# A change to a kernel

A Trainium2 kernel in Tile for eight cores. Each change is traced through the code before it is run; then its result is given, and at the end why.

## The inputs

From the reference program:

~~~python
D_MODEL = 1024
BATCH = 1
SEQ = 256
DEPTH = 1
CHUNK = 64
N_META = 16
CONV_CH = D_MODEL
CONV_WIDTH = 31
FOX_HEADS = 16
FOX_HEAD_DIM = 64
FOX_WIDTH = FOX_HEADS * FOX_HEAD_DIM
Q_BLOCK = 128
N_EXPERTS = 32
TOP_K = 4
D_EXPERT = D_MODEL
SWIGLU_ALPHA = 1.702
SWIGLU_LIMIT = 7.0
MOE_BLOCK = 256
RMS_EPS = 1e-5
LN_EPS = 1e-5
FORGET_BIAS_INIT = 3.0
OFF_GLU = 0
OFF_Q = OFF_GLU + 2 * CONV_CH
OFF_K = OFF_Q + FOX_WIDTH
OFF_V = OFF_K + FOX_WIDTH
OFF_F = OFF_V + FOX_WIDTH
OFF_GA = OFF_F + FOX_HEADS
OFF_GB = OFF_GA + D_MODEL
IN_COLS = OFF_GB + D_MODEL
kernel_name = 'hybrid_conv_fox_moe_streaming_block'
_drawn_inputs = setup_float32
def setup_float32(seed: int = 0) -> dict:
    key = jax.random.key(0)
    ks = jax.random.split(key, 24)
    f32 = jnp.float32
    nrm = lambda k, shape, s: jax.random.normal(k, shape, f32) * s
    b_in = nrm(ks[4], (DEPTH, IN_COLS), 0.02).at[:, OFF_F:OFF_GA].add(FORGET_BIAS_INIT)
    return {
        'x': nrm(ks[0], (BATCH, SEQ, D_MODEL), 1.0),
        'meta_tokens': nrm(ks[1], (N_META, D_MODEL), 1.0),
        'attn_norm_g': 1.0 + nrm(ks[2], (DEPTH, D_MODEL), 0.05),
        'w_in': nrm(ks[3], (DEPTH, D_MODEL, IN_COLS), D_MODEL ** -0.5),
        'b_in': b_in,
        'conv_w': nrm(ks[5], (DEPTH, CONV_WIDTH, CONV_CH), CONV_WIDTH ** -0.5),
        'conv_b': nrm(ks[6], (DEPTH, CONV_CH), 0.02),
        'conv_ln_g': 1.0 + nrm(ks[7], (DEPTH, CONV_CH), 0.05),
        'conv_ln_b': nrm(ks[8], (DEPTH, CONV_CH), 0.02),
        'w_conv_out': nrm(ks[9], (DEPTH, CONV_CH, D_MODEL), CONV_CH ** -0.5),
        'w_attn_out': nrm(ks[10], (DEPTH, FOX_WIDTH, D_MODEL), FOX_WIDTH ** -0.5),
        'w_mix_out': nrm(ks[11], (DEPTH, D_MODEL, D_MODEL), D_MODEL ** -0.5),
        'ffn_norm_g': 1.0 + nrm(ks[12], (DEPTH, D_MODEL), 0.05),
        'router_w': nrm(ks[13], (DEPTH, D_MODEL, N_EXPERTS), D_MODEL ** -0.5),
        'router_b': nrm(ks[14], (DEPTH, N_EXPERTS), 0.01),
        'w_gu': nrm(ks[15], (DEPTH, N_EXPERTS, D_MODEL, 2 * D_EXPERT), D_MODEL ** -0.5),
        'b_gu': nrm(ks[16], (DEPTH, N_EXPERTS, 2 * D_EXPERT), 0.01),
        'w_down': nrm(ks[17], (DEPTH, N_EXPERTS, D_EXPERT, D_MODEL), D_EXPERT ** -0.5),
        'b_down': nrm(ks[18], (DEPTH, N_EXPERTS, D_MODEL), 0.01),
        'final_norm_g': 1.0 + nrm(ks[19], (D_MODEL,), 0.05),
    }
def setup_float32(seed=0):
    import zlib
    import numpy as np
    out = dict(_drawn_inputs(seed))
    spreads = {}
    factors = {'b_gu': 8.0, 'b_down': 8.0}
    for name, (base, spread) in spreads.items():
        noise = np.random.default_rng([zlib.crc32(name.encode()), seed]).standard_normal(out[name].shape)
        drawn = base * np.exp(spread * noise) if base else spread * noise
        out[name] = __import__('jax').numpy.asarray(drawn.astype(out[name].dtype))
    for name, factor in factors.items():
        out[name] = (out[name] * factor).astype(out[name].dtype)
    return out
def setup_inputs():
    return {k: jnp.asarray(v).astype(jnp.bfloat16) for k, v in setup_float32(0).items()}
~~~

## The kernel

This version passes the check below. Parts that the changes do not touch are left out, as marked.

~~~python
import contextlib
import concourse.bass as bass
from concourse import mybir
BF = mybir.dt.bfloat16
F32 = mybir.dt.float32
OP = mybir.AluOpType
AF = mybir.ActivationFunctionType
AXL = mybir.AxisListType
GROUP = [list(range(8))]
AX = ("core_a", "core_b", "hbm")
CAP = 64
NE = 4
def input_shard_spec():
    return {
        "w_gu": (None, AX, None, None),
        "w_down": (None, AX, None, None),
        "b_gu": (None, AX, None),
        "b_down": (None, AX, None),
        "conv_w": (None, None, AX),
        "conv_b": (None, AX),
        "conv_ln_g": (None, AX),
        "conv_ln_b": (None, AX),
# ... lines 23 to 26 left out
def kernel(tc, ins, outs):
# ... lines 28 to 30 left out
    with es:
        const = es.enter_context(tc.tile_pool(name="const", bufs=1))
        wp = es.enter_context(tc.tile_pool(name="wp", bufs=8))
# ... lines 34 to 36 left out
        early = mid.enter_context(tc.tile_pool(name="early", bufs=1))
        xt = early.tile([128, 2, 1024], BF, name="xt")
        mt = early.tile([16, 1024], BF, name="mt")
        weights = [[wp.tile([128, 8, 1024], BF, name="wt") for _ in range(3)]]
# ... lines 41 to 44 left out
        rowa = early.tile([39, 128], BF, name="rowa")
        rowb = early.tile([10, 128], BF, name="rowb")
# ... lines 47 to 50 left out
        wf = early.tile([128, 8, 4], BF, name="wf")
        bf4 = early.tile([4, 1], BF, name="bf4")
        wgrp = {}
        chain = []
        DEPTH = 4
        def sload(out, in_, throttle=True):
            d = nc.sync.dma_start(out=out, in_=in_)
            if throttle and len(chain) >= DEPTH:
                tc.add_manual_dep(d.ins, chain[-DEPTH].ins.name, mybir.DependencyInfo(mybir.DependencyClass.Sync, mybir.DependencyReason.DATA), reason="dma depth")
            chain.append(d)
        def wcols(name, off, throttle=True):
            w = early.tile([128, 8, 128], BF, name="w_" + name, tag="wg", bufs=5)
            for hf in range(2):
                sload(w[:, 4 * hf:4 * hf + 4, :], win[:, 4 * hf:4 * hf + 4, bass.ds(sp_pid * 128 + off, 128)], throttle)
            wgrp[name] = w
# ... lines 66 to 75 left out
        wco = const.tile([128, 8, 128], BF, name="wco")
        wao = const.tile([128, 8, 128], BF, name="wao")
# ... lines 78 to 80 left out
        wmix = const.tile([128, 1024], BF, name="wmix")
# ... lines 82 to 85 left out
        xo = const.tile([128, 256], BF, name="xo")
        for c in range(4):
            smalls.append((xo[32 * c:32 * c + 32, :], ins["x"][0].rearrange("(t r) n -> t r n", t=2)[:, bass.ds(sp_pid * 16, 16), c * 256:c * 256 + 256]))
        fg = const.tile([128, 256], BF, name="fg")
        ng = const.tile([128, 256], BF, name="ng")
        rw = const.tile([128, 8, 32], BF, name="rw")
        rbb = const.tile([32, 32], BF, name="rbb")
        bgg = const.tile([8, NE, 128], BF, name="bgg")
        bgu = const.tile([8, NE, 128], BF, name="bgu")
        bdn = const.tile([NE, 1024], BF, name="bdn")
# ... lines 96 to 102 left out
        def wload(out, in_, throttle):
            sload(out, in_, throttle)
            if smalls and len(chain) % 2:
                o, i = smalls.pop(0)
                nc.sync.dma_start(out=o, in_=i)
        def load_expert(e, tiles, load, k0=0):
            for k in range(k0, 8):
                load(tiles[0][:, k, :], ins["w_gu"][0, e, k * 128:(k + 1) * 128, 0:1024])
            for k in range(8):
                load(tiles[1][:, k, :], ins["w_gu"][0, e, k * 128:(k + 1) * 128, 1024:2048])
            wdv = ins["w_down"][0, e].rearrange("(k p) c -> p k c", p=128)
            for c in range(4):
                for hf in range(2):
                    load(tiles[2][:, 2 * c + hf, :].rearrange("p (k n) -> p k n", k=4), wdv[:, 4 * hf:4 * hf + 4, c * 256:c * 256 + 256])
        for e in range(NE):
            if e > 0:
                weights.append([wp.tile([128, 8, 1024], BF, name="wt") for _ in range(3)])
            load_expert(e, weights[e], lambda o, i: wload(o, i, e < 3), 1 if e == 0 else 0)
        warm = const.tile([128, 2], F32, name="warm")
        nc.vector.memset(warm[:], 0.0)
        ident = const.tile([128, 128], BF, name="ident")
        gp.memset(ident[:], 1.0)
        gp.affine_select(out=ident[:], in_=ident[:], pattern=[[-1, 128]], compare_op=OP.is_equal, fill=0.0, base=0, channel_multiplier=1)
        onesf = const.tile([128, 128], F32, name="onesf")
        nc.vector.memset(onesf[:], 1.0)
        mhalf = const.tile([128, 3], F32, name="mhalf")
        nc.vector.memset(mhalf[:], -0.5)
        identf = const.tile([128, 128], F32, name="identf")
        gp.tensor_copy(identf[:], ident[:])
        cmask = const.tile([128, 128], BF, name="cmask")
        gp.memset(cmask[:], 0.0)
        gp.affine_select(out=cmask[:], in_=cmask[:], pattern=[[-1, 128]], compare_op=OP.is_ge, fill=-1.0e30, base=0, channel_multiplier=1)
        selh = early.tile([4, 2, 128], BF, name="selh")
        msk = early.tile([4, 2], F32, name="msk")
# ... lines 137 to 139 left out
        lnw = const.tile([128, 1], BF, name="lnw")
        gp.memset(lnw[:], 1.0 / 1024)
        ones4 = early.tile([4, 272], F32, name="ones4")
# ... lines 143 to 145 left out
        ps = mid.enter_context(tc.tile_pool(name="ps", bufs=2, space=bass.MemoryType.PSUM))
        BA, BB, BQ, BK, BV, BGA, BGB, CB, LG, LB = range(10)
        ET = mybir.EngineType
        order = tc.manual_schedule(engines={ET.PE, ET.Activation, ET.DVE})
        order.__enter__()
        V, A, T = nc.vector, nc.scalar, nc.tensor
        A.activation(warm[:, 0:1], warm[:, 1:2], AF.Exp)
        pra = ps.tile([128, 39], BF, name="tr")
        T.transpose(pra[:], rowa[:], ident[0:39, 0:39])
        cola = const.tile([128, 8], F32, name="cola")
        V.tensor_copy(cola[:], pra[:, 0:8])
        hcw = early.tile([128, 31], F32, name="hcw")
        V.tensor_scalar(out=hcw[:], in0=pra[:, 8:39], scalar1=0.5, scalar2=None, op0=OP.mult)
        diag = early.tile([128, 31, 128], BF, name="diag")
        def diags(a, b):
            for w in range(a, b):
                V.tensor_scalar(out=diag[:, w, :], in0=ident[:], scalar1=hcw[:, w:w + 1], scalar2=None, op0=OP.mult)
        ssq = early.tile([128, 3], F32, name="ssq")
        gp.memset(ssq[:], 1.0)
        sqj = early.tile([128, 1024], BF, name="sqj")
        sqk = early.tile([128, 1024], BF, name="sqk", tag="dg")
        xnT = early.tile([128, 8, 272], BF, name="xnT")
        diags(0, 10)
        A.activation(sqj[:], xt[:, 0, :], AF.Square, scale=1.0 / 32, accum_out=ssq[:, 0:1])
        for k in range(8):
            pt = ps.tile([128, 272], BF, name="tr" if k % 4 < 2 else "sc")
# ... lines 172 to 179 left out
        V.scalar_tensor_tensor(out=sqk[:], in0=xt[:, 1, :], scalar=1.0 / 1024, in1=xt[:, 1, :], op0=OP.mult, op1=OP.mult, accum_out=ssq[:, 1:2])
        A.activation(sqj[0:16, :], mt[:], AF.Square, scale=1.0 / 32, accum_out=ssq[0:16, 2:3])
        rst = early.tile([128, 3], F32, name="rst")
        V.tensor_scalar(out=ssq[:], in0=ssq[:], scalar1=1e-5, scalar2=None, op0=OP.add)
        gp.tensor_tensor(out=rst[:], in0=ssq[:], in1=mhalf[:, 0:3], op=OP.pow)
        rbc = early.tile([128, 272], F32, name="rbc")
        def mm8(name, lo=0):
            w = wgrp[name]
            p = ps.tile([128, 272], F32, name="mm")
            for k in range(8):
                T.matmul(p[:, 0:272 - lo], w[:, k, :], xnT[:, k, lo:272], start=(k == 0), stop=(k == 7))
            return p
        def scaled(name, p, lo=0):
            o = early.tile([128, 272], F32, name="o_" + name, tag="o", bufs=3)
            V.tensor_tensor(out=o[:, 0:272 - lo], in0=p[:, 0:272 - lo], in1=rbc[:, lo:272], op=OP.mult)
            return o
        pb = mm8("b")
        prow = ps.tile([128, 10], BF, name="tr")
        T.transpose(prow[:], rowb[:], ident[0:10, 0:10])
        diags(10, 14)
        colv = const.tile([128, 10], F32, name="colv")
        V.tensor_copy(colv[:], prow[:])
        half = const.tile([128, 10], F32, name="half")
        V.tensor_scalar(out=half[:], in0=colv[:], scalar1=0.5, scalar2=None, op0=OP.mult)
        dgr = early.tile([128, 272], F32, name="dgr")
        V.tensor_scalar(out=dgr[0:16, 0:16], in0=ident[0:16, 0:16], scalar1=rst[0:16, 2:3], scalar2=None, op0=OP.mult)
# ... lines 206 to 208 left out
        prb = ps.tile([128, 272], F32, name="tr")
# ... lines 210 to 214 left out
        sgb = early.tile([128, 272], F32, name="sgb")
        A.activation(sgb[:], ob[:], AF.Tanh, bias=half[:, BB:BB + 1], scale=0.5)
        oa = scaled("a", pa)
        V.tensor_scalar(out=oa[:], in0=oa[:], scalar1=colv[:, BA:BA + 1], scalar2=None, op0=OP.add)
        glu = early.tile([128, 286], BF, name="glu")
        gp.memset(glu[:, 0:14], 0.0)
        V.scalar_tensor_tensor(out=glu[:, 14:286], in0=sgb[:], scalar=1.0, in1=oa[:], op0=OP.add, op1=OP.mult)
        gp.tensor_copy(wf[:, :, 2:4], wf[:, :, 0:2])
        pf = ps.tile([128, 272], F32, name="mm")
        for k in range(8):
            T.matmul(pf[0:4, :], wf[:, k, :], xnT[:, k, :], start=(k == 0), stop=(k == 7))
        pc = ps.tile([128, 256], F32, name="acc")
# ... lines 227 to 229 left out
        bff = early.tile([4, 1], F32, name="bff")
        gp.tensor_copy(bff[:], bf4[:])
        zf = early.tile([4, 272], F32, name="zf")
        V.tensor_tensor(out=zf[:], in0=pf[0:4, :], in1=rbc[0:4, :], op=OP.mult)
        V.tensor_scalar(out=zf[:], in0=zf[:], scalar1=bff[:], scalar2=None, op0=OP.add)
        za = early.tile([4, 272], F32, name="za")
        A.activation(za[:], zf[:], AF.Abs)
        A.activation(za[:], za[:], AF.Exp, scale=-1.0)
        V.tensor_scalar(out=zf[:], in0=zf[:], scalar1=0.0, scalar2=None, op0=OP.min)
        A.activation(za[:], za[:], AF.Ln, bias=1.0)
        ub = early.tile([128, 256], BF, name="ub")
        V.tensor_scalar(out=ub[:], in0=pc[:], scalar1=colv[:, CB:CB + 1], scalar2=None, op0=OP.add)
        usq = early.tile([128, 256], BF, name="usq")
# ... lines 243 to 245 left out
        pst = ps.tile([128, 4], F32, name="tr")
# ... lines 247 to 250 left out
        stl = early.tile([128, 4], F32, name="stl")
        V.tensor_copy(stl[:], pst[:])
        stall = const.tile([128, 8, 4], F32, name="stall")
        with tc.collective(replica_groups=GROUP, shared_outs=[stall[:]], sems=1, stream="u") as cc:
            (r,) = cc.sems
            n = cc.remote_dma_broadcast_einops(stall[:], stl[:], remote_sem=r, repeat="R p f -> S p R f")
            cc.wait_inc(r, n, acquire=[stall[:]])
        ok = scaled("k", pk)
        u = early.tile([128, 256], F32, name="u")
        kT = early.tile([128, 272], BF, name="kT")
        V.tensor_scalar(out=kT[:], in0=ok[:], scalar1=colv[:, BK:BK + 1], scalar2=None, op0=OP.add)
        pq = mm8("q", lo=16)
        oq = scaled("q", pq, lo=16)
        qT = early.tile([128, 256], BF, name="qT")
        V.tensor_scalar(out=qT[:], in0=oq[:, 0:256], scalar1=colv[:, BQ:BQ + 1], scalar2=None, op0=OP.add)
        V.tensor_tensor(out=za[:], in0=za[:], in1=zf[:], op=OP.subtract)
        cum = zf
        V.tensor_tensor_scan(out=cum[:], data0=ones4[:], data1=za[:], initial=0.0, op0=OP.mult, op1=OP.add)
        chi = early.tile([4, 272], BF, name="chi")
        V.tensor_scalar(out=chi[:], in0=cum[:], scalar1=8.0, scalar2=None, op0=OP.mult)
        clo = za
        V.scalar_tensor_tensor(out=clo[:], in0=cum[:], scalar=8.0, in1=chi[:], op0=OP.mult, op1=OP.subtract)
        V.tensor_scalar(out=clo[:], in0=clo[:], scalar1=msk[:, 1:2], scalar2=None, op0=OP.mult)
        ck = early.tile([4, 272], BF, name="ck")
        V.scalar_tensor_tensor(out=ck[:], in0=chi[:], scalar=msk[:, 0:1], in1=clo[:], op0=OP.mult, op1=OP.add)
        V.tensor_scalar(out=u[:], in0=pc[:], scalar1=colv[:, CB:CB + 1], scalar2=None, op0=OP.add)
        mx = early.tile([128, 4], F32, name="mx")
        sm = early.tile([128, 4], F32, name="sm")
        pT_A = early.tile([128, 2, 256], BF, name="pT_A")
        pT_M = early.tile([16, 2, 256], BF, name="pT_M")
        pT_B = early.tile([128, 2, 128], BF, name="pT_B")
        sps, prs = [], []
        def scores(i):
            qt, h = i // 2, i % 2
            nk = 144 + 128 * qt
            sp = ps.tile([128, 272], F32, name="sc")
# ... lines 287 to 292 left out
            p = early.tile([128, 272], BF, name="P%d" % i)
            A.activation(p[:, 0:nk], sp[:, 0:nk], AF.Exp, bias=mx[:, i:i + 1], scale=0.125, accum_out=sm[:, i:i + 1])
            prs.append(p)
        def normalise(i):
            nk = 144 + 128 * (i // 2)
            p = prs[i]
            V.reciprocal(sm[:, i:i + 1], sm[:, i:i + 1])
            V.tensor_scalar(out=p[:, 0:nk], in0=p[:, 0:nk], scalar1=sm[:, i:i + 1], scalar2=None, op0=OP.mult)
# ... lines 301 to 303 left out
        for i, (lo, n) in enumerate(((0, 16), (16, 128), (144, 128))):
            pv = ps.tile([128, 272], F32, name="mm")
            for k in range(8):
                T.matmul(pv[0:n, 0:128], xnT[:, k, lo:lo + n], wgrp["v"][:, k, :], start=(k == 0), stop=(k == 7))
            v = early.tile([128, 128], BF, name="v%d" % i)
            A.mul(v[0:n, :], pv[0:n, 0:128], rst[0:n, (2, 0, 1)[i]:(2, 0, 1)[i] + 1])
            vt.append(v)
        st = early.tile([128, 4], F32, name="st")
        V.reduce_sum(st[:], stall[:].rearrange("p r s -> p s r"), axis=AXL.X)
        msq = early.tile([128, 2], F32, name="msq")
        V.tensor_tensor(out=msq[:], in0=st[:, 0:2], in1=st[:, 0:2], op=OP.mult)
        V.tensor_tensor(out=msq[:], in0=st[:, 2:4], in1=msq[:], op=OP.subtract)
        rn = early.tile([128, 4], F32, name="rn")
        V.tensor_scalar(out=msq[:], in0=msq[:], scalar1=0.0, scalar2=1e-5, op0=OP.max, op1=OP.add)
# ... lines 318 to 321 left out
        V.scalar_tensor_tensor(out=rn[:, 2:4], in0=st[:, 0:2], scalar=-1.0, in1=rn[:, 0:2], op0=OP.mult, op1=OP.mult)
        dg = early.tile([128, 4, 128], F32, name="dg")
# ... lines 324 to 326 left out
        tA = ps.tile([128, 2, 256], BF, name="tr")
        tM = ps.tile([16, 2, 256], BF, name="tr")
        tB = ps.tile([128, 2, 128], BF, name="mm")
        def ptrans(i):
            qt, h = i // 2, i % 2
            qs = slice(qt * 128, qt * 128 + 128)
            T.transpose(tM[:, h, qs], prs[i][:, 0:16], ident[:])
            T.transpose(tA[:, h, qs], prs[i][:, 16:144], ident[:])
            if qt == 1:
                T.transpose(tB[:, h, :], prs[i][:, 144:272], ident[:])
        ptrans(0)
        ptrans(1)
        plb = ps.tile([128, 2, 256], F32, name="acc")
# ... lines 340 to 342 left out
        V.tensor_tensor(out=u[:], in0=u[:], in1=plb[:, 0, :], op=OP.mult)
        V.tensor_tensor(out=u[:], in0=u[:], in1=plb[:, 1, :], op=OP.add)
        lth = early.tile([128, 256], F32, name="lth", tag="sgb")
        A.activation(lth[:], u[:], AF.Tanh, bias=half[:, LB:LB + 1], scale=half[:, LG:LG + 1])
        z = early.tile([128, 256], F32, name="z")
        V.tensor_scalar(out=z[:], in0=u[:], scalar1=colv[:, LG:LG + 1], scalar2=colv[:, LB:LB + 1], op0=OP.mult, op1=OP.add)
        sl = early.tile([128, 256], BF, name="sl")
        V.scalar_tensor_tensor(out=sl[:], in0=lth[:], scalar=1.0, in1=z[:], op0=OP.add, op1=OP.mult)
        sall = const.tile([128, 8, 256], BF, name="sall")
        aall = const.tile([128, 8, 256], BF, name="aall")
        def agc(dst, src, nm):
            with tc.collective(replica_groups=GROUP, shared_outs=[dst[:]], sems=1, stream=nm) as cc:
                (r,) = cc.sems
                n = cc.remote_dma_broadcast_einops(dst[:], src[:], remote_sem=r, repeat="R p f -> S p R f")
                cc.wait_inc(r, n, acquire=[dst[:]])
        agc(sall, sl, "s")
        ptrans(2)
# ... lines 360 to 363 left out
        po = ps.tile([128, 256], F32, name="acc")
# ... lines 365 to 369 left out
        at = early.tile([128, 256], BF, name="at")
        V.tensor_scalar(out=at[:], in0=po[:], scalar1=colv[:, BV:BV + 1], scalar2=None, op0=OP.add)
        agc(aall, at, "a")
        tg = []
        for i, nm in enumerate(("ga", "gb")):
            og = scaled(nm, mm8(nm, lo=16), lo=16)
            g = const.tile([128, 256], F32, name="t" + nm)
# ... lines 377 to 381 left out
        late = mid.enter_context(tc.tile_pool(name="late", bufs=1, reuse_waits="tile"))
        ps = mid.enter_context(tc.tile_pool(name="ps2", bufs=1, space=bass.MemoryType.PSUM, reuse_waits="tile"))
        ut = late.tile([128, 128], BF, name="ut")
        gp.memset(ut[:], 1.0)
        gp.affine_select(out=ut[:], in_=ut[:], pattern=[[1, 128]], compare_op=OP.is_gt, fill=0.0, base=0, channel_multiplier=-1)
        ones = late.tile([128, 128], BF, name="ones")
        gp.memset(ones[:], 1.0)
        iota = late.tile([128, CAP], F32, name="iota")
        gp.iota(iota[:], pattern=[[1, CAP]], base=1, channel_multiplier=0, allow_small_or_imprecise_dtypes=True)
        b4 = late.tile([128, 4, 32], F32, name="b4")
# ... lines 392 to 395 left out
        sum32 = late.tile([128, 2, 32], BF, name="sum32")
# ... lines 397 to 399 left out
        rwf = late.tile([128, 8, 32], F32, name="rwf")
        gp.tensor_copy(rwf[:], rw[:])
        pA = ps.tile([128, 256], F32, name="b0")
        for k in range(8):
            nc.tensor.matmul(pA[:], wco[:, k, :], sall[:, k, :], start=(k == 0), stop=(k == 7))
        m1 = late.tile([128, 256], F32, name="m1", tag="g")
        nc.vector.scalar_tensor_tensor(out=m1[:], in0=tg[0][:], scalar=1.0, in1=pA[:], op0=OP.add, op1=OP.mult)
        pB = ps.tile([128, 256], F32, name="b1")
        for k in range(8):
            nc.tensor.matmul(pB[:], wao[:, k, :], aall[:, k, :], start=(k == 0), stop=(k == 7))
        m2 = late.tile([128, 256], F32, name="m2", tag="uu")
        nc.vector.scalar_tensor_tensor(out=m2[:], in0=tg[1][:], scalar=1.0, in1=pB[:], op0=OP.add, op1=OP.mult)
        mg = late.tile([128, 256], BF, name="mg")
        nc.vector.scalar_tensor_tensor(out=mg[:], in0=m1[:], scalar=0.5, in1=m2[:], op0=OP.mult, op1=OP.add)
        def a2a(dst, srcs, stream):
            with tc.collective(replica_groups=GROUP, shared_outs=[dst[:]], sems=1, stream=stream) as cc:
                (r,) = cc.sems
                n = 0
                for t in range(2):
                    n += cc.remote_dma_broadcast_einops(dst[:, t, :], srcs[t][:], remote_sem=r, rearrange="R (S p) n -> S (R p) n", sizes={"S": 8})
                cc.wait_inc(r, n, acquire=[dst[:]])
        def ag(dst, src, stream):
            with tc.collective(replica_groups=GROUP, shared_outs=[dst[:]], sems=1, stream=stream) as cc:
                (r,) = cc.sems
                n = 0
                for c in range(4):
                    n += cc.remote_dma_broadcast_einops(dst[:, :, c, :], src[32 * c:32 * c + 32, :], remote_sem=r, repeat="R (t p) n -> S (R p) t n", sizes={"t": 2})
                cc.wait_inc(r, n, acquire=[dst[:]])
        def gather_sum(p, src):
            for t in range(2):
                for c in range(4):
                    nc.tensor.matmul(p[32 * c:32 * c + 32, :], sum32[:, t, :], src[:, t, c * 256:c * 256 + 256], start=False, stop=(t == 1), tile_position=(0, 32 * c), skip_group_check=True)
        def tok_rstd(src, tag):
            junk = late.tile([128, 256], BF, name="junk")
            sq = late.tile([128, 1], F32, name="sq" + tag)
            nc.scalar.activation(junk[:], src, AF.Square, scale=1.0 / 32, accum_out=sq[:])
            pr = ps.tile([128, 1], F32, name="b3")
            nc.tensor.matmul(pr[:], b4f, sq[:], start=True, stop=True)
            rs = late.tile([128, 1], F32, name="rs" + tag)
            nc.vector.tensor_scalar(out=sq[:], in0=pr[:], scalar1=1e-5, scalar2=None, op0=OP.add)
            gp.tensor_tensor(out=rs[:], in0=sq[:], in1=mhalf[:, 0:1], op=OP.pow)
            return rs
        mixps = []
        for t in range(2):
            mixp = late.tile([128, 1024], BF, name="mixp%d" % t)
            for hh in range(2):
                pm = ps.tile([128, 512], F32, name="b%d" % (4 + 2 * t + hh))
# ... lines 447 to 452 left out
        mixr = late.tile([128, 2, 1024], BF, name="mixr")
        a2a(mixr, mixps, "m")
        ph = ps.tile([128, 256], F32, name="b2")
        nc.tensor.matmul(ph[:], ident[:], xo[:], start=True, stop=False, skip_group_check=True)
        gather_sum(ph, mixr)
        rs = tok_rstd(ph[:], "h")
        h2f = late.tile([128, 256], F32, name="h2f")
        nc.vector.tensor_tensor(out=h2f[:], in0=ph[:], in1=fg[:], op=OP.mult)
        hn = late.tile([128, 256], BF, name="hn")
        nc.vector.tensor_scalar(out=hn[:], in0=h2f[:], scalar1=rs[:], scalar2=None, op0=OP.mult)
        hnall = late.tile([128, 2, 4, 256], BF, name="hnall")
        ag(hnall, hn, "h")
        h2 = late.tile([128, 256], F32, name="h2")
        nc.scalar.copy(h2[:], ph[:])
        pht = ps.tile([128, 2, 128], F32, name="b0")
        for hh in range(2):
            nc.tensor.transpose(pht[:, hh, :], h2f[:].rearrange("p (n h) -> p h n", h=2)[:, hh, :], identf[:])
        hT = late.tile([128, 2, 4, 32], F32, name="hT")
        nc.vector.tensor_copy(hT[:].rearrange("p a c b -> p (a c b)"), pht[:].rearrange("p a b -> p (a b)"))
        plg = ps.tile([32, 32], F32, name="b1")
# ... lines 473 to 475 left out
        lg = late.tile([32, 32], F32, name="lg")
        nc.vector.scalar_tensor_tensor(out=lg[:], in0=plg[:], scalar=rs[0:32, :], in1=rbb[:], op0=OP.mult, op1=OP.add)
        m8 = late.tile([32, 8], F32, name="m8")
        nc.vector.max(m8[:], lg[:])
        nm = late.tile([32, 1], F32, name="nm")
        nc.vector.tensor_scalar(out=nm[:], in0=m8[:, 0:1], scalar1=-1.0, scalar2=None, op0=OP.mult)
        ex = late.tile([32, 32], F32, name="ex")
        nc.scalar.activation(ex[:], lg[:], AF.Exp, bias=nm[:])
        gs = late.tile([32, 1], F32, name="gs")
        gt = late.tile([32, 32], F32, name="gt")
        nc.vector.scalar_tensor_tensor(out=gt[:], in0=lg[:], scalar=m8[:, 3:4], in1=ex[:], op0=OP.is_ge, op1=OP.mult, accum_out=gs[:])
        nc.vector.reciprocal(gs[:], gs[:])
        nc.vector.tensor_scalar(out=gt[:], in0=gt[:], scalar1=gs[:], scalar2=None, op0=OP.mult)
        gl = late.tile([128, 2, NE], F32, name="gl")
        with tc.collective(replica_groups=GROUP, shared_outs=[gl[:]], sems=1, stream="g") as cc:
            (r,) = cc.sems
            n = 0
            for t in range(2):
                n += cc.remote_dma_broadcast_einops(gl[:, t, :], gt[16 * t:16 * t + 16, :], remote_sem=r, rearrange="R p (S e) -> S (R p) e", sizes={"S": 8})
            cc.wait_inc(r, n, acquire=[gl[:]])
        order = tc.manual_schedule(engines={ET.PE, ET.Activation, ET.DVE})
        order.__enter__()
        mk = late.tile([128, 2, NE], BF, name="mk")
        V.tensor_scalar(out=mk[:], in0=gl[:], scalar1=0.0, scalar2=None, op0=OP.is_gt)
        pp = ps.tile([128, 3, NE], F32, name="b1")
        T.matmul(pp[:, 0, :], ut[:], mk[:, 0, :], start=True, stop=True)
# ... lines 502 to 505 left out
        pos = late.tile([128, 2, NE], F32, name="pos")
        V.scalar_tensor_tensor(out=pos[:], in0=pp[:, 0:2, :], scalar=1.0, in1=mk[:], op0=OP.add, op1=OP.mult)
        glb = late.tile([128, 2, NE], BF, name="glb")
        gp.tensor_copy(glb[:], gl[:])
        gh = late.tile([128, 2, NE], F32, name="gh")
        gp.tensor_scalar(out=gh[:], in0=gl[:], scalar1=0.5, scalar2=None, op0=OP.mult)
        def bc(ap, n):
            return ap.unsqueeze(3).to_broadcast([128, 2, n, CAP])
        def one_hot(S, es, eng):
            n = len(es)
            eng.tensor_tensor(out=S[:], in0=iota[:].unsqueeze(1).unsqueeze(1).to_broadcast([128, 2, n, CAP]), in1=bc(pos[:, :, es[0]:es[0] + n], n), op=OP.is_equal)
        def gather(S, n, xe, banks):
            per = 2 if n > 1 else 8
            for kk in range(8 // per):
                pgx = ps.tile([128, per, n * CAP], F32, name=banks[kk])
                for j in range(per):
                    k = kk * per + j
                    for t in range(2):
                        T.matmul(pgx[:, j, :], hnall[:, t, k // 2, (k % 2) * 128:(k % 2) * 128 + 128], S[:, t].rearrange("p e c -> p (e c)"), start=(t == 0), stop=(t == 1))
                if kk % 2 == 0:
                    V.tensor_copy(xe[kk][:], pgx[:])
                else:
                    A.copy(xe[kk][:], pgx[:])
        def combine_matrix(GT, S, es, eng, bank, s0=0):
            n = len(es)
            G2 = late.tile([128, 2, n, 2, CAP], BF, name="G2")
            for d in range(2):
                eng.tensor_tensor(out=G2[:, :, :, d, :], in0=S[:, :, es[0] - s0:es[0] - s0 + n, :], in1=bc(gh[:, :, es[0]:es[0] + n], n), op=OP.mult)
            pgt = ps.tile([2 * CAP, 2, n, 128], BF, name=bank)
            for t in range(2):
                for i in range(n):
                    T.transpose(pgt[:, t, i, :], G2[:, t, i].rearrange("p d c -> p (d c)"), ident[:])
            A.copy(GT[:, :, 0:n, :], pgt[:])
        pbt = ps.tile([128, 2, NE, 8], BF, name="b0")
# ... lines 540 to 542 left out
        bT = late.tile([128, 2, NE, 8], F32, name="bT")
        A.copy(bT[:], pbt[:])
        S = late.tile([128, 2, NE, CAP], BF, name="S")
        one_hot(S, range(NE), V)
        xe = [late.tile([128, 2, NE * CAP], BF, name="xe%d" % kk) for kk in range(4)]
        gather(S, NE, xe, ["b4", "b5", "b6", "b7"])
        mcnt = late.tile([1, 1], F32, name="mcnt")
        V.reduce_max(mcnt[:], pp[0:1, 2, :], axis=AXL.X)
        over = late.tile([1, 1], mybir.dt.int32, name="over")
        V.tensor_scalar(out=over[:], in0=mcnt[:], scalar1=float(CAP), scalar2=None, op0=OP.is_gt)
        def up_half(e, w, x, bank, mid=None):
            p = ps.tile([128, 8, CAP], F32, name=bank)
            for k in range(8):
                for j in range(8):
                    T.matmul(p[:, j, :], w[:, k, j * 128:j * 128 + 128], x(k), start=(k == 0 and j == 0), stop=(k == 7), skip_group_check=True)
                if mid and k == 3:
                    mid()
            return p
        def biased(p, gu, e, name):
            o = late.tile([128, 8, CAP], BF, name=name)
            V.tensor_tensor(out=o[:], in0=p[:], in1=bT[:, gu, e, :].unsqueeze(2).to_broadcast([128, 8, CAP]), op=OP.add)
            return o
        def act_gate(pg, e):
            g = biased(pg, 0, e, "g")
            V.tensor_scalar(out=g[:], in0=g[:], scalar1=7.0, scalar2=None, op0=OP.min)
            tt = late.tile([128, 8, CAP], BF, name="tt")
            A.activation(tt[:], g[:], AF.Tanh, scale=0.851)
            h = late.tile([128, 8, CAP], BF, name="h", bufs=2)
            V.scalar_tensor_tensor(out=h[:], in0=tt[:], scalar=1.0, in1=g[:], op0=OP.add, op1=OP.mult)
            return h
        def act_up(pu, h, e):
            uu = biased(pu, 1, e, "uu")
            V.tensor_scalar(out=uu[:], in0=uu[:], scalar1=7.0, scalar2=-7.0, op0=OP.min, op1=OP.max)
            act = late.tile([128, 8, CAP], BF, name="act", bufs=3)
            V.scalar_tensor_tensor(out=act[:], in0=uu[:], scalar=1.0, in1=h[:], op0=OP.add, op1=OP.mult)
            return act
        def down(pyc, act, wd, c, ks):
            for k in ks:
                d = k % 2
                T.matmul(pyc[CAP * d:CAP * d + CAP, :], act[:, k, :], wd[:, 2 * c + k // 4, (k % 4) * 256:(k % 4) * 256 + 256], start=(k < 2), stop=(k >= 6), skip_group_check=True)
        def down_all(act, wd, tag, banks):
            ys = []
            for hh in range(2):
                py = ps.tile([2 * CAP, 2, 256], F32, name=banks[hh])
                for c in range(2):
                    down(py[:, c, :], act, wd, 2 * hh + c, range(8))
                y = late.tile([2 * CAP, 512], BF, name="y%s%d" % (tag, hh))
                A.copy(y[:], py[:].rearrange("p a b -> p (a b)"))
                ys.append(y)
            return ys
        def xs(e):
            return lambda k: xe[k // 2][:, k % 2, e * CAP:e * CAP + CAP]
        def down_pair(act2, wd2, banks):
            ys = []
            for hh in range(2):
                py = ps.tile([2 * CAP, 2, 256], F32, name=banks[hh])
                for c in range(2):
                    for k in range(8):
                        for d in range(2):
                            T.matmul(py[CAP * d:CAP * d + CAP, c, :], act2[d][:, k, :], wd2[d][:, 2 * (2 * hh + c) + k // 4, (k % 4) * 256:(k % 4) * 256 + 256], start=(k == 0), stop=(k == 7), skip_group_check=True)
                y = late.tile([2 * CAP, 512], BF, name="yp%d" % hh)
                A.copy(y[:], py[:].rearrange("p a b -> p (a b)"))
                ys.append(y)
            return ys
        GT = late.tile([2 * CAP, 2, 2, 128], BF, name="GT")
        GP = late.tile([2 * CAP, 2, 128], BF, name="GP")
        accs = {}
        def combine(t, e, GTv, ys):
            for hh in range(2):
                if (t, hh) not in accs:
                    accs[t, hh] = ps.tile([128, 512], F32, name=("b6", "b7", "b0", "b1")[2 * t + hh])
                    T.matmul(accs[t, hh][:], glT[:, t, :], bdn[:, hh * 512:hh * 512 + 512], start=True, stop=False, skip_group_check=True)
                T.matmul(accs[t, hh][:], GTv, ys[hh][:], start=False, stop=False, skip_group_check=True)
# ... lines 616 to 619 left out
        Gp = late.tile([128, 2, 2, CAP], BF, name="Gp")
        gp.tensor_tensor(out=Gp[:], in0=S[:, :, 0:2, :], in1=bc(gh[:, :, 0:2], 2), op=OP.mult)
        pgp = ps.tile([2 * CAP, 2, 128], BF, name="b7")
# ... lines 623 to 626 left out
        pgl = ps.tile([NE, 2, 128], BF, name="b7")
        for t in range(2):
            T.transpose(pgl[:, t, :], glb[:, t, :], ident[:])
        glT = late.tile([NE, 2, 128], BF, name="glT")
# ... lines 631 to 635 left out
        def middle():
            y2 = down_all(act2, weights[2][2], "2", ["b4", "b5"])
            combine(1, 0, GP[:, 1, :], yp)
            for t in range(2):
                combine(t, 2, GT[:, t, 0, :], y2)
        h3 = act_gate(up_half(3, weights[3][0], xs(3), "b2", middle), 3)
        wx = [wp.tile([128, 8, 1024], BF, name="wt") for _ in range(3)]
        bx = [w[0:1].rearrange("p k c -> p (k c)") for w in (wco, wao)]
        pe = late.tile([128, 2, 1], F32, name="pe")
        ge = late.tile([128, 2, 1], F32, name="ge")
        Sx = late.tile([128, 2, CAP], BF, name="Sx")
        Gx = late.tile([128, 2, CAP], BF, name="Gx")
        GTx = late.tile([CAP, 2, 128], BF, name="GTx")
        xx = late.tile([128, 8, CAP], BF, name="xx")
        ax = late.tile([128, 8, CAP], BF, name="ax")
        gx = late.tile([CAP, 512], BF, name="gx", tag="g")
        tx = late.tile([CAP, 512], BF, name="tx", tag="tt")
        ux = late.tile([CAP, 512], BF, name="ux", tag="uu")
        yx = late.tile([CAP, 1024], BF, name="yx", tag="mixp0")
        bk = [ps.tile([128, 512], F32, name="b%d" % i) for i in (2, 4, 5)]
        flag = nc.values_load(over[0:1, 0:1], min_val=0, max_val=1)
        with tc.If(flag > 0):
            with tc.For_i(0, NE) as e:
# ... lines 659 to 666 left out
                with tc.For_i(0, 3):
# ... lines 668 to 670 left out
                    for t in range(2):
                        T.matmul(bk[2][0:CAP, t * 128:t * 128 + 128], Gx[:, t, :], ident[:], start=True, stop=True)
                    A.copy(GTx[:].rearrange("p t n -> p (t n)"), bk[2][0:CAP, 0:256])
                    for k in range(8):
                        for t in range(2):
                            T.matmul(bk[0][:, k * CAP:k * CAP + CAP], hnall[:, t, k // 2, (k % 2) * 128:(k % 2) * 128 + 128], Sx[:, t, :], start=(t == 0), stop=(t == 1))
                    A.copy(xx[:].rearrange("p k c -> p (k c)"), bk[0][:, 0:8 * CAP])
                    for n in range(2):
                        ns = slice(n * 512, n * 512 + 512)
                        for i in range(2):
                            T.matmul(bk[i][0:CAP, :], ones[0:1, 0:CAP], bx[i][:, ns], start=True, stop=False)
                            for k in range(8):
                                T.matmul(bk[i][0:CAP, :], xx[:, k, :], wx[i][:, k, ns], start=False, stop=(k == 7))
# ... lines 684 to 691 left out
                    for n in range(2):
                        for k in range(8):
                            T.matmul(bk[n][0:CAP, :], ax[:, k, :], wx[2][:, k, n * 512:n * 512 + 512], start=(k == 0), stop=(k == 7))
                        A.copy(yx[:, n * 512:n * 512 + 512], bk[n][0:CAP, :])
                    for t in range(2):
                        for hh in range(2):
                            T.matmul(accs[t, hh][:], GTx[:, t, :], yx[:, hh * 512:hh * 512 + 512], start=False, stop=False, skip_group_check=True)
        e = NE - 1
        act3 = act_up(up_half(e, weights[e][1], xs(e), "b3"), h3, e)
        pz = ps.tile([128, 256], F32, name="b2")
        T.matmul(pz[:], identf[:], h2[:], start=True, stop=False, skip_group_check=True)
        moeps = []
        def combine_chunk(c, y):
            mo = late.tile([128, 2, 256], BF, name="moep%d" % c)
            for t in range(2):
                av = accs[t, c // 2][:, (c % 2) * 256:(c % 2) * 256 + 256]
                T.matmul(av, GT[:, t, 1, :], y[:], start=False, stop=True, skip_group_check=True)
                if t == 0:
                    V.tensor_copy(mo[:, t, :], av)
                else:
                    A.copy(mo[:, t, :], av)
            moeps.append(mo)
        ylast = None
        for c in range(4):
            py = ps.tile([2 * CAP, 256], F32, name="b%d" % (4 + c % 2))
            down(py[:], act3, weights[e][2], c, range(4))
            if ylast is not None:
                combine_chunk(c - 1, ylast)
            down(py[:], act3, weights[e][2], c, range(4, 8))
            ylast = late.tile([2 * CAP, 256], BF, name="ysl%d" % c)
            A.copy(ylast[:], py[:])
        combine_chunk(3, ylast)
        moer = late.tile([128, 2, 1024], BF, name="moer", tag="mixr")
        with tc.collective(replica_groups=GROUP, shared_outs=[moer[:]], sems=1, stream="m2") as cc:
            (r,) = cc.sems
            n = 0
            for c in range(4):
                n += cc.remote_dma_broadcast_einops(moer[:, :, c * 256:c * 256 + 256], moeps[c][:], remote_sem=r, rearrange="R (S p) t n -> S (R p) t n", sizes={"S": 8})
            cc.wait_inc(r, n, acquire=[moer[:]])
        gather_sum(pz, moer)
        yo = late.tile([128, 256], BF, name="yo")
        V.tensor_tensor(out=yo[:], in0=pz[:], in1=ng[:], op=OP.mult)
        yall = late.tile([128, 2, 4, 256], BF, name="yall", tag="hnall")
        ag(yall, yo, "y")
        rs = tok_rstd(pz[:], "y")
        rsa = late.tile([128, 2], F32, name="rsa")
        with tc.collective(replica_groups=GROUP, shared_outs=[rsa[:]], sems=1, stream="z") as cc:
            (r,) = cc.sems
            n = cc.remote_dma_broadcast_einops(rsa[:], rs[0:32, :], remote_sem=r, repeat="R (t p) f -> S (R p) (t f)", sizes={"t": 2})
            cc.wait_inc(r, n, acquire=[rsa[:]])
        for t in range(2):
            yt = late.tile([128, 1024], BF, name="yt%d" % t, tag="mixp%d" % t)
            V.tensor_scalar(out=yt[:], in0=yall[:, t, :, :].rearrange("p c n -> p (c n)"), scalar1=rsa[:, t:t + 1], scalar2=None, op0=OP.mult)
            (nc.sync if t == 0 else nc.scalar).dma_start(out=out[0, t * 128:t * 128 + 128, :], in_=yt[:])
# ... lines 746 to 748 left out
~~~

## The check

Each version is built for the chip and then run in the instruction-level simulator with its race detector on. The run must end, and the outputs must be finite and agree with the reference within bounds. A version can fail by a data race, a semaphore race, a deadlock, NaN or inf, wrong values, a read of memory that it has not written, or a refusal by the build. The simulator fills memory that was never written with NaN and refuses most reads of bytes that still belong to an earlier tile. Tile gives a tile its slot at its first write; tiles of one tag take their slots in the order in which the code first writes them, while other ready work may be reordered; a deadlock over slots is found when the kernel is built. The race detector takes semaphore waits and drains, with what follows from them, as order. Queue order serves between TensorE's matmuls and transposes, except in the row-tile case below; on another engine it does not order a compute instruction's write after an earlier compute instruction's read, whatever the distance. It also counts as data races, when nothing orders them, two engines on one PSUM bank and 32-partition quadrant, reads included; two matmuls from different row tiles of one tiling mode into one bank and quadrant; and two Pool instructions in which different Q7 cores both read or both write the same 16 partitions, the cores being counted from each operand's start partition. A wait on an engine's compute instruction covers its earlier compute instructions. Most reads of SBUF or PSUM bytes last written under another tensor's name are refused, padding included.

## Change 1, to the kernel above

~~~diff
--- before.py
+++ after.py
@@ -108,8 +108,14 @@
         def load_expert(e, tiles, load, k0=0):
             for k in range(k0, 8):
                 load(tiles[0][:, k, :], ins["w_gu"][0, e, k * 128:(k + 1) * 128, 0:1024])
-            for k in range(8):
-                load(tiles[1][:, k, :], ins["w_gu"][0, e, k * 128:(k + 1) * 128, 1024:2048])
+            if e < NE - 1:
+                for k in range(8):
+                    load(tiles[1][:, k, :], ins["w_gu"][0, e, k * 128:(k + 1) * 128, 1024:2048])
+            else:
+                wuv = ins["w_gu"][0, e, :, 1024:2048].rearrange("(k p) c -> p k c", p=128)
+                for q in range(4):
+                    for hf in range(2):
+                        load(tiles[1][:, 2 * q + hf, :].rearrange("p (k n) -> p k n", k=4), wuv[:, 4 * hf:4 * hf + 4, q * 256:q * 256 + 256])
             wdv = ins["w_down"][0, e].rearrange("(k p) c -> p k c", p=128)
             for c in range(4):
                 for hf in range(2):
@@ -419,12 +425,10 @@
                     n += cc.remote_dma_broadcast_einops(dst[:, t, :], srcs[t][:], remote_sem=r, rearrange="R (S p) n -> S (R p) n", sizes={"S": 8})
                 cc.wait_inc(r, n, acquire=[dst[:]])
         def ag(dst, src, stream):
-            with tc.collective(replica_groups=GROUP, shared_outs=[dst[:]], sems=1, stream=stream) as cc:
+            with tc.collective(replica_groups=GROUP, shared_outs=[dst], sems=1, stream=stream) as cc:
                 (r,) = cc.sems
-                n = 0
-                for c in range(4):
-                    n += cc.remote_dma_broadcast_einops(dst[:, :, c, :], src[32 * c:32 * c + 32, :], remote_sem=r, repeat="R (t p) n -> S (R p) t n", sizes={"t": 2})
-                cc.wait_inc(r, n, acquire=[dst[:]])
+                n = cc.remote_dma_broadcast_einops(dst, src, remote_sem=r, repeat="R (c t p) n -> S (R p) c t n", sizes={"t": 2, "p": 16})
+                cc.wait_inc(r, n, acquire=[dst])
         def gather_sum(p, src):
             for t in range(2):
                 for c in range(4):
@@ -460,8 +464,8 @@
         nc.vector.tensor_tensor(out=h2f[:], in0=ph[:], in1=fg[:], op=OP.mult)
         hn = late.tile([128, 256], BF, name="hn")
         nc.vector.tensor_scalar(out=hn[:], in0=h2f[:], scalar1=rs[:], scalar2=None, op0=OP.mult)
-        hnall = late.tile([128, 2, 4, 256], BF, name="hnall")
-        ag(hnall, hn, "h")
+        hnall = late.tile([128, 4, 2, 256], BF, name="hnall")
+        ag(hnall[:], hn[:], "h")
         h2 = late.tile([128, 256], F32, name="h2")
         nc.scalar.copy(h2[:], ph[:])
         pht = ps.tile([128, 2, 128], F32, name="b0")
@@ -489,9 +493,7 @@
         gl = late.tile([128, 2, NE], F32, name="gl")
         with tc.collective(replica_groups=GROUP, shared_outs=[gl[:]], sems=1, stream="g") as cc:
             (r,) = cc.sems
-            n = 0
-            for t in range(2):
-                n += cc.remote_dma_broadcast_einops(gl[:, t, :], gt[16 * t:16 * t + 16, :], remote_sem=r, rearrange="R p (S e) -> S (R p) e", sizes={"S": 8})
+            n = cc.remote_dma_broadcast_einops(gl[:], gt[:], remote_sem=r, rearrange="R (t p) (S e) -> S (R p) t e", sizes={"t": 2, "S": 8})
             cc.wait_inc(r, n, acquire=[gl[:]])
         order = tc.manual_schedule(engines={ET.PE, ET.Activation, ET.DVE})
         order.__enter__()
@@ -521,7 +523,7 @@
                 for j in range(per):
                     k = kk * per + j
                     for t in range(2):
-                        T.matmul(pgx[:, j, :], hnall[:, t, k // 2, (k % 2) * 128:(k % 2) * 128 + 128], S[:, t].rearrange("p e c -> p (e c)"), start=(t == 0), stop=(t == 1))
+                        T.matmul(pgx[:, j, :], hnall[:, k // 2, t, (k % 2) * 128:(k % 2) * 128 + 128], S[:, t].rearrange("p e c -> p (e c)"), start=(t == 0), stop=(t == 1))
                 if kk % 2 == 0:
                     V.tensor_copy(xe[kk][:], pgx[:])
                 else:
@@ -673,7 +675,7 @@
                     A.copy(GTx[:].rearrange("p t n -> p (t n)"), bk[2][0:CAP, 0:256])
                     for k in range(8):
                         for t in range(2):
-                            T.matmul(bk[0][:, k * CAP:k * CAP + CAP], hnall[:, t, k // 2, (k % 2) * 128:(k % 2) * 128 + 128], Sx[:, t, :], start=(t == 0), stop=(t == 1))
+                            T.matmul(bk[0][:, k * CAP:k * CAP + CAP], hnall[:, k // 2, t, (k % 2) * 128:(k % 2) * 128 + 128], Sx[:, t, :], start=(t == 0), stop=(t == 1))
                     A.copy(xx[:].rearrange("p k c -> p (k c)"), bk[0][:, 0:8 * CAP])
                     for n in range(2):
                         ns = slice(n * 512, n * 512 + 512)
@@ -697,10 +699,22 @@
                         for hh in range(2):
                             T.matmul(accs[t, hh][:], GTx[:, t, :], yx[:, hh * 512:hh * 512 + 512], start=False, stop=False, skip_group_check=True)
         e = NE - 1
-        act3 = act_up(up_half(e, weights[e][1], xs(e), "b3"), h3, e)
-        pz = ps.tile([128, 256], F32, name="b2")
-        T.matmul(pz[:], identf[:], h2[:], start=True, stop=False, skip_group_check=True)
-        moeps = []
+        act3 = late.tile([128, 8, CAP], BF, name="act", bufs=3)
+        wu, x3 = weights[e][1], xs(e)
+        sqv = late.tile([128, 2], F32, name="sqv")
+        A.activation(sqv[:, 0:1], warm[:, 1:2], AF.Sqrt)
+        for q in range(4):
+            pu = ps.tile([128, 2, CAP], F32, name=("b3", "b4", "b5", "b3")[q])
+            for k in range(8):
+                for j in range(2):
+                    T.matmul(pu[:, j, :], wu[:, 2 * q + k // 4, (k % 4) * 256 + j * 128:(k % 4) * 256 + j * 128 + 128], x3(k), start=(k == 0 and j == 0), stop=(k == 7), skip_group_check=True)
+            uq = late.tile([128, 2, CAP], BF, name="uq", bufs=2)
+            V.tensor_tensor(out=uq[:], in0=pu[:], in1=bT[:, 1, e, 2 * q:2 * q + 2].unsqueeze(2).to_broadcast([128, 2, CAP]), op=OP.add)
+            V.tensor_scalar(out=uq[:], in0=uq[:], scalar1=7.0, scalar2=-7.0, op0=OP.min, op1=OP.max)
+            V.scalar_tensor_tensor(out=act3[:, 2 * q:2 * q + 2, :], in0=uq[:], scalar=1.0, in1=h3[:, 2 * q:2 * q + 2, :], op0=OP.add, op1=OP.mult)
+            if q == 1:
+                pz = ps.tile([128, 256], F32, name="b2")
+                T.matmul(pz[:], identf[:], h2[:], start=True, stop=False, skip_group_check=True)
         def combine_chunk(c, y):
             mo = late.tile([128, 2, 256], BF, name="moep%d" % c)
             for t in range(2):
@@ -710,38 +724,55 @@
                     V.tensor_copy(mo[:, t, :], av)
                 else:
                     A.copy(mo[:, t, :], av)
-            moeps.append(mo)
-        ylast = None
+            return mo
+        ylast, moeps = None, []
         for c in range(4):
             py = ps.tile([2 * CAP, 256], F32, name="b%d" % (4 + c % 2))
             down(py[:], act3, weights[e][2], c, range(4))
             if ylast is not None:
-                combine_chunk(c - 1, ylast)
+                moeps.append(combine_chunk(c - 1, ylast))
             down(py[:], act3, weights[e][2], c, range(4, 8))
             ylast = late.tile([2 * CAP, 256], BF, name="ysl%d" % c)
             A.copy(ylast[:], py[:])
-        combine_chunk(3, ylast)
-        moer = late.tile([128, 2, 1024], BF, name="moer", tag="mixr")
-        with tc.collective(replica_groups=GROUP, shared_outs=[moer[:]], sems=1, stream="m2") as cc:
-            (r,) = cc.sems
-            n = 0
-            for c in range(4):
-                n += cc.remote_dma_broadcast_einops(moer[:, :, c * 256:c * 256 + 256], moeps[c][:], remote_sem=r, rearrange="R (S p) t n -> S (R p) t n", sizes={"S": 8})
-            cc.wait_inc(r, n, acquire=[moer[:]])
-        gather_sum(pz, moer)
-        yo = late.tile([128, 256], BF, name="yo")
-        V.tensor_tensor(out=yo[:], in0=pz[:], in1=ng[:], op=OP.mult)
-        yall = late.tile([128, 2, 4, 256], BF, name="yall", tag="hnall")
-        ag(yall, yo, "y")
-        rs = tok_rstd(pz[:], "y")
-        rsa = late.tile([128, 2], F32, name="rsa")
-        with tc.collective(replica_groups=GROUP, shared_outs=[rsa[:]], sems=1, stream="z") as cc:
-            (r,) = cc.sems
-            n = cc.remote_dma_broadcast_einops(rsa[:], rs[0:32, :], remote_sem=r, repeat="R (t p) f -> S (R p) (t f)", sizes={"t": 2})
-            cc.wait_inc(r, n, acquire=[rsa[:]])
+        parts = ((0, 3), (3, 4))
+        moer = [late.tile([128, c1 - c0, 2, 256], BF, name="moer%d" % i, tag=("mixr", "hT")[i]) for i, (c0, c1) in enumerate(parts)]
+        yall = [late.tile([128, c1 - c0, 2, 129], F32, name="yall%d" % i, tag=("hnall", "S")[i]) for i, (c0, c1) in enumerate(parts)]
+        ysq = late.tile([128, 129], F32, name="ysq")
+        acc = ysq[:, 128:129]
+        yo = ysq[:].bitcast(BF)[:, 0:256]
+        def exchange(i):
+            c0, c1 = parts[i]
+            with tc.collective(replica_groups=GROUP, shared_outs=[moer[i][:]], sems=1, stream="m2%d" % i) as cc:
+                (r,) = cc.sems
+                n = 0
+                for c in range(c0, c1):
+                    n += cc.remote_dma_broadcast_einops(moer[i][:, c - c0], moeps[c][:], remote_sem=r, rearrange="R (S p) t n -> S (R p) t n", sizes={"S": 8})
+                cc.wait_inc(r, n, acquire=[moer[i][:]])
+        def finish(i):
+            c0, c1 = parts[i]
+            for t in range(2):
+                for c in range(c0, c1):
+                    T.matmul(pz[32 * c:32 * c + 32, :], sum32[:, t, :], moer[i][:, c - c0, t, :], start=False, stop=(t == 1), tile_position=(0, 32 * c), skip_group_check=True)
+            rows = slice(32 * c0, 32 * c1)
+            junk = late.tile([128, 256], BF, name="junk")
+            A.activation(junk[rows, :], pz[rows, :], AF.Square, scale=1.0 / 32, accum_out=acc[rows, :])
+            V.tensor_tensor(out=yo[rows, :], in0=pz[rows, :], in1=ng[rows, :], op=OP.mult)
+            ag(yall[i][:], ysq[rows, :], "y%d" % i)
+        exchange(0)
+        moeps.append(combine_chunk(3, ylast))
+        exchange(1)
+        finish(0)
+        ssq = [y[:].rearrange("p c t n -> p t c n")[:, :, :, 128] for y in yall]
+        finish(1)
+        V.reduce_sum(sqv[:], ssq[0], axis=AXL.X)
+        V.tensor_scalar(out=sqv[:], in0=sqv[:], scalar1=1e-5, scalar2=None, op0=OP.add)
+        V.tensor_tensor(out=sqv[:], in0=sqv[:], in1=ssq[1][:, :, 0], op=OP.add)
+        A.activation(sqv[:], sqv[:], AF.Sqrt)
+        V.reciprocal(sqv[:], sqv[:])
         for t in range(2):
             yt = late.tile([128, 1024], BF, name="yt%d" % t, tag="mixp%d" % t)
-            V.tensor_scalar(out=yt[:], in0=yall[:, t, :, :].rearrange("p c n -> p (c n)"), scalar1=rsa[:, t:t + 1], scalar2=None, op0=OP.mult)
-            (nc.sync if t == 0 else nc.scalar).dma_start(out=out[0, t * 128:t * 128 + 128, :], in_=yt[:])
+            for i, (c0, c1) in enumerate(parts):
+                V.tensor_scalar(out=yt[:, c0 * 256:c1 * 256].rearrange("p (c n) -> p c n", n=256), in0=yall[i][:].bitcast(BF)[:, :, t, 0:256], scalar1=sqv[:, t:t + 1], scalar2=None, op0=OP.mult)
+                (nc.sync if t == 0 else nc.scalar).dma_start(out=out[0, t * 128:t * 128 + 128, c0 * 256:c1 * 256], in_=yt[:, c0 * 256:c1 * 256])
         order.__exit__(None, None, None)
         mid.close()
~~~

### Trace

1. Hunks in order.
   - `load_expert`: the up half of expert 3 goes into `tiles[1]` as eight [128, 4, 256] blocks.
   - `ag`: one broadcast `"R (c t p) n -> S (R p) c t n"`; it now takes APs.
   - `hnall` becomes [128, 4, 2, 256].
   - `gl`: one broadcast instead of two.
   - Both `gather` and the overflow loop index `hnall[:, k // 2, t, ...]`.
   - Expert 3's up half becomes four quarters `pu` in banks b3, b4, b5, b3, with `uq` (bufs=2), `act3` on tag "act", a Sqrt into `sqv`, and `pz` in b2 at q == 1.
   - The tail has two exchanges (streams m20, m21; tags mixr, hT) and two gathers (y0, y1; tags hnall, S), with squares carried in column 128 of `ysq`. `tok_rstd(…, "y")` and stream "z" are removed, and the output goes out in four DMAs.

2. Does the expert 3 layout match its reader? The load puts row block k = 4hf+k', columns q*256.., at slot 2q+hf, offset k'*256. The reader takes `wu[:, 2 * q + k // 4, (k % 4) * 256 + j * 128...]`.
   - q=0, k=0, j=0: slot 0, offset 0.
   - q=1, k=5, j=1: slot 3, offset 384, which is row block 5, column 256+128.
   - q=3, k=7, j=1: slot 7, offset 896.
   All agree. Hidden block 2q+j matches `bT[:, 1, e, 2q:2q+2]` and `h3[:, 2q:2q+2]`. The loop still makes eight loads, so `len(chain) % 2` and the throttle see the same count. Lines 659 to 666 are left out, but the overflow code reads `wx[2][:, k, n * 512...]`, a plain layout that `load_expert` does not write, so that path fills `wx` otherwise.

3. Do the quarters keep their banks apart?
   - `pu` is 2*64*4 = 512 bytes, inside one bank. Start is set only at k=0, j=0. The Trainium skill's PSUM page says such a matmul clears the bits of the whole bank, so j=1 at k=0 overwrites and later k add. No other group is open in b3, b4 or b5.
   - q=3 takes b3 again once the Vector add has read q=0. That add needs only q=0's matmuls, which precede on PE, so there is no cycle.
   - q=1 takes b4 after `middle` and `bk[1]`; q=2 takes b5 after `bk[2]`. `py` for c=0 takes b4 after q=1's add, and c=1 takes b5 after q=2's.
   - `pz` takes b2 after `act_gate` has read h3's product and after `bk[0]`. All of these come earlier in the code.

4. Is `act3` complete before `down`? Blocks 0-1, 2-3, 4-5 and 6-7 are written for q = 0..3. `down` with `range(4)` reads blocks 0 to 3, and then 4 to 7. As the fourth tile of tag "act" with three slots, it waits for the oldest, whose reads precede. `uq` at q=2 needs q=0's last Vector reader, which is earlier in Vector order. The suspicion ends here.

5. Does the reshaped `ag` move the same rows? Row 32c+16t+p goes to receiver row 16R+p at [c, t]. The old call took `src[32 * c:32 * c + 32]` as (t p) into [:, t, c], the same mapping. For k=5, `hnall[:, 2, t, 128:256]` is chunk 2, columns 640 to 767 of the model, as before. The overflow loop has the same index.
   In the `gl` call, gt row 16t+p, column 4S+e, goes to [16R+p, t, e] on core S, again the old result.

6. Do the new source views step partitions in a later dimension? The DMA page warns that a non-leading dimension over partitions mis-addresses in a plain AP. Here `remote_dma_broadcast_einops` receives `gt[:]` and `ysq[rows, :]`, with the split named in a pattern. How it breaks up "(t p)" is not printed. The old `"R (t p) n -> S (R p) t n"` had to split partitions into an outer t and inner p as well, and its results were checked, so the helper resolves that split. With c in front, (c t) is one index of step 16, the same form with count 8, 6 or 2. A residual doubt stays with the helper, with no printed line against it.

7. Do the tail's shapes fit? `moer0` is [128, 3, 2, 256] BF, 3072 bytes in the 4096 of mixr. `moer1` is 1024 bytes, and hT is 2*4*32*4 = 1024. `yall0` is 3*2*129*4 = 3096 bytes in the 4096 of hnall. `yall1` is 1032 bytes against S's 1024, so that tag grows slightly. Growth from `ysq`, `uq` and `sqv` is about 1 KiB, against the dropped `yo`; the whole total cannot be formed.
   Old readers of each tag (among them `plg` for hT; gathers and `G2` for S; the overflow gathers for hnall) all precede the collectives, whose `shared_outs` declare the landing tile, so peers wait for it.

8. Are all bytes of `ysq` written before they leave? `yo` is BF elements 0 to 255, F32 columns 0 to 127; `acc` is column 128. finish(0) writes rows 0:96 of both and sends 96 rows (c=3); finish(1) does rows 96:128 (c=1). No byte sent is unwritten. Could a pair of BF values read as F32 be NaN? The exponent comes from the high BF value, which is finite, and equal dtypes do not cast.

9. `exchange(0)` reads moeps[0..2]. The loop appends at c = 1, 2, 3, giving three entries; chunk 3 is appended before `exchange(1)`. Each exchange sums n over its own broadcasts and has its own stream and semaphore. y0 depends on m20, and y1 on m21 and, behind finish(0) on PE, on m20 too, with one program on all cores, so no wait cycle forms and these four share no count.

10. Is `pz` safe in two passes? c=0,1,2 write quadrants 0 to 2 at `tile_position=(0, 32 * c)`, all in row tile 0, and c=3 writes quadrant 3. The bits were set by the identity matmul, so `start=False` adds to h2. Square on Scalar and the product on Vector both read that bank, which would be a collision if unordered, but they touch one tile and Tile's bank tracking serializes the pair. finish(1)'s matmuls touch quadrant 3 only. The reads at 96:128 have matching start partitions in `pz`, `ng` and `ysq`.

11. Is the norm the same? `acc` is the sum of (x/32)^2 over 256 columns. `ssq[0]` is [128, 2, 3], reduced to [128, 2]; then comes 1e-5, then chunk 3's share, Sqrt and reciprocal. That equals the old power of -0.5, in F32. The early Sqrt reads `warm[:, 1:2]`, set to 0, and its result is overwritten by `reduce_sum`, tracked on the same tile. The ScalarE page warns of table sets, but the compiler places loads; Sqrt's tested error is 58 ULP, far below BF rounding.

12. Output: `yall.bitcast(BF)` is [128, c, 2, 258], and [:, :, t, 0:256] skips the square. It lands in yt columns 0:768 and 768:1024, both written before their own DMA. t selects tokens 128t+16R+p, as `rsa[:, t]` did.

13. No fault was found. The riskiest new access is the gather of `ysq` with the square packed behind BF data. It is closed by `acc = ysq[:, 128:129]` with `yo` covering 0 to 127 on the same rows. What remains is the helper's handling of "(c t p)" and the slightly larger tag. The forecast is a pass.

Verdict before the run: it passes the check (chance of passing: 78 in 100).

### Result

The version passed the check.

## Why change 1 passed

A near version produced NaN or inf:

~~~text
concourse.bass_interp.WorkerFailure: Worker process crashed during simulation: 4 (exit code 1), 7 (exit code 1)
Worker 4 raised bass_rust.NonfiniteError: ysq_1871 has 1 nan elements, 0.0040374677002583985%
(The other workers' errors are in this exception's `raised`, and on stderr.)
~~~

From that version to this one:

~~~diff
--- before.py
+++ after.py
@@ -737,7 +737,8 @@
         parts = ((0, 3), (3, 4))
         moer = [late.tile([128, c1 - c0, 2, 256], BF, name="moer%d" % i, tag=("mixr", "hT")[i]) for i, (c0, c1) in enumerate(parts)]
-        yall = [late.tile([128, c1 - c0, 2, 258], BF, name="yall%d" % i, tag=("hnall", "S")[i]) for i, (c0, c1) in enumerate(parts)]
-        ysq = late.tile([128, 258], BF, name="ysq")
-        acc = ysq[:].bitcast(F32)[:, 128:129]
+        yall = [late.tile([128, c1 - c0, 2, 129], F32, name="yall%d" % i, tag=("hnall", "S")[i]) for i, (c0, c1) in enumerate(parts)]
+        ysq = late.tile([128, 129], F32, name="ysq")
+        acc = ysq[:, 128:129]
+        yo = ysq[:].bitcast(BF)[:, 0:256]
         def exchange(i):
             c0, c1 = parts[i]
@@ -756,5 +757,5 @@
             junk = late.tile([128, 256], BF, name="junk")
             A.activation(junk[rows, :], pz[rows, :], AF.Square, scale=1.0 / 32, accum_out=acc[rows, :])
-            V.tensor_tensor(out=ysq[rows, 0:256], in0=pz[rows, :], in1=ng[rows, :], op=OP.mult)
+            V.tensor_tensor(out=yo[rows, :], in0=pz[rows, :], in1=ng[rows, :], op=OP.mult)
             ag(yall[i][:], ysq[rows, :], "y%d" % i)
         exchange(0)
@@ -762,5 +763,5 @@
         exchange(1)
         finish(0)
-        ssq = [y[:].rearrange("p c t n -> p t c n").bitcast(F32)[:, :, :, 128] for y in yall]
+        ssq = [y[:].rearrange("p c t n -> p t c n")[:, :, :, 128] for y in yall]
         finish(1)
         V.reduce_sum(sqv[:], ssq[0], axis=AXL.X)
@@ -772,5 +773,5 @@
             yt = late.tile([128, 1024], BF, name="yt%d" % t, tag="mixp%d" % t)
             for i, (c0, c1) in enumerate(parts):
-                V.tensor_scalar(out=yt[:, c0 * 256:c1 * 256].rearrange("p (c n) -> p c n", n=256), in0=yall[i][:, :, t, 0:256], scalar1=sqv[:, t:t + 1], scalar2=None, op0=OP.mult)
+                V.tensor_scalar(out=yt[:, c0 * 256:c1 * 256].rearrange("p (c n) -> p c n", n=256), in0=yall[i][:].bitcast(BF)[:, :, t, 0:256], scalar1=sqv[:, t:t + 1], scalar2=None, op0=OP.mult)
                 (nc.sync if t == 0 else nc.scalar).dma_start(out=out[0, t * 128:t * 128 + 128, c0 * 256:c1 * 256], in_=yt[:, c0 * 256:c1 * 256])
         order.__exit__(None, None, None)
~~~

The weak place is `ysq`, which packs 256 bfloat16 products and one float32 sum of squares into 516 bytes per partition, because the simulator tests what an instruction handles for non-finite values in the dtype of the access, and the send of `ysq[rows, :]` takes the tile's own dtype. That rule is read from the message's element count and from the repair, not from a skill page.

The near version declared `ysq = late.tile([128, 258], BF, name="ysq")` and wrote the sum through `acc = ysq[:].bitcast(F32)[:, 128:129]`. One NaN at 0.0040374677 percent means 24768 elements, which is 96 × 258: the rows 0:96 of `finish(0)` seen as bfloat16. The passing version sends the same bytes and its outputs are finite, so no product and no sum is NaN; the element is the low half of one float32 sum. Its mantissa bits are arbitrary, and read as bfloat16 they can have all exponent bits set. That the error named workers 4 and 7 fits a data-dependent bit pattern. The message does not name the element or the instruction.

The passing line `ysq = late.tile([128, 129], F32, name="ysq")` keeps the sum a genuine float32. The products are written through `yo = ysq[:].bitcast(BF)[:, 0:256]`; a pair of them read as float32 takes its exponent from the high one, and a finite bfloat16 never has all exponent bits set. The receiving side matches: `yall` is F32 too, and the products are read back with `.bitcast(BF)`. The bytes sent are the same either way.

On a chip. No chip run of this version is shown, and a pass in the simulator leaves that open.

The trace in hindsight. The forecast was right. Step 8 decided it: it asked whether "a pair of BF values read as F32" could be NaN and closed it with the exponent of the high value, which is what separates the two versions; step 13 named the same packing as the riskiest access. Recounted: 3096 and 1032 bytes for `yall`, 1024 for `S`, slots and offsets 3/384 and 7/896, row counts 96 and 32. The result settles the doubt in step 6 about "(c t p)", and the slightly larger tag in step 7. Steps 3, 4 and 7 lean on left-out lines for earlier users of the banks, the "act" count and the `plg` matmuls; step 2's remark on how `wx` is filled is a guess.

To carry over. When a change packs values of two dtypes into one tile for a single send, check which dtype the tile is declared with: a float32 seen as bfloat16 halves can show a NaN, while finite bfloat16 pairs seen as float32 cannot.
